# A change to a kernel

A Trainium2 kernel in Tile. Each change is traced through the code before it is run; then its result is given, and at the end why.

## The inputs

From the reference program:

~~~python
D_MODEL = 2048
BATCH = 1
SEQ = 1024
DEPTH = 1
D_MIX = D_MODEL
D_GMLP = D_MIX // 2
D_LRU = D_MIX - D_GMLP
CHUNK = 128
GMLP_HEAD_DIM = 128
N_GMLP_HEADS = D_GMLP // GMLP_HEAD_DIM
LRU_BLOCK = 128
N_LRU_BLOCKS = D_LRU // LRU_BLOCK
CONV_WIDTH = 4
LRU_C = 8.0
D_PLE = 256
EPS = 1e-6
D_IN_PROJ = 3 * D_GMLP + 2 * D_LRU
kernel_name = "hymba_gmlp_rglru_sandwich_ple"
_first_inputs = setup_inputs
_narrow_inputs = setup_inputs
~~~

The reference program's inputs, by name, type and shape:

~~~text
x: float32 [1, 1024, 2048]
p: float32 [1, 1, 1024, 256]
pre_g: float32 [1, 2048]
w_in: float32 [1, 2048, 5120]
gmlp_ln_g: float32 [1, 1024]
gmlp_ln_b: float32 [1, 1024]
gmlp_ws: float32 [1, 8, 128, 128]
gmlp_bs: float32 [1, 8, 128]
conv_w: float32 [1, 4, 1, 1024]
conv_b: float32 [1, 1024]
w_a: float32 [1, 8, 128, 128]
b_a: float32 [1, 8, 128]
w_x: float32 [1, 8, 128, 128]
b_x: float32 [1, 8, 128]
lam: float32 [1, 1024]
gmlp_out_g: float32 [1, 1024]
lru_out_g: float32 [1, 1024]
w_out: float32 [1, 2048, 2048]
post_g: float32 [1, 2048]
w_pe: float32 [1, 256, 2048]
w_pg: float32 [1, 2048, 2048]
~~~

## The kernel

This version passes the check below. Parts that the changes do not touch are left out, as marked.

~~~python
from contextlib import ExitStack
import concourse.bass as bass
import concourse.tile as tile
from concourse import mybir
from concourse.masks import make_identity
from concourse._compat import with_exitstack
F32 = mybir.dt.float32
F32R = mybir.dt.float32r
AF = mybir.ActivationFunctionType
ALU = mybir.AluOpType
P = 128
T = 1024
D = 2048
TH = 512
NH = 8
NC = 4
EPS = 1e-6
N_RAW = 5
N_HL = 3
N_ACT = 32
N_LD = 4
N_H = 8
_COLS = [("pre_g", 16), ("ln_g", 8), ("ln_b", 8), ("conv_w", 32), ("conv_b", 8), ("b_a", 8),
         ("b_x", 8), ("lam", 8), ("gmlp_out_g", 8), ("lru_out_g", 8), ("post_g", 16)]
_OFF = {}
_n = 0
for _name, _w in _COLS:
    _OFF[_name] = _n
    _n += _w
# ... lines 30 to 38 stand in the diff
def block_kernel(ctx: ExitStack, tc: tile.TileContext, xq, pT, w_v, w_l1, w_l2, w_u1, w_u2, w_o1, w_o2, w_g1,
                 w_g2, w_e, wsT, w_ax, cols, bs, outq):
    nc = tc.nc
    cpool = ctx.enter_context(tc.tile_pool(name="const", bufs=1))
    pool = ctx.enter_context(tc.tile_pool(name="work", bufs=1))
    zp = ctx.enter_context(tc.tile_pool(name="zp", bufs=8, space=bass.MemoryType.PSUM))
    dpool = ctx.enter_context(tc.tile_pool(name="spill", bufs=1, space=bass.MemoryType.DRAM))
    HALF = [slice(0, TH), slice(TH, T)]
    load, store = nc.sync, nc.scalar
    def dram(name, *shape):
        return dpool.tile(list(shape), F32, name=name)
    def quarters(name):
# ... lines 51 to 57 stand in the diff
    ones_r = cpool.tile([P, P], F32R, name="ones_r")
    ones = ones_r.bitcast(F32)
    ident = cpool.tile([P, P], F32, name="ident")
    def col(name, i):
        o = _OFF[name] + i
        return cv[:, o:o + 1]
    def t_raw():
        return pool.tile([P, T], F32, tag="raw", bufs=N_RAW, name="w_raw")
    def t_act(name, dtype=F32, shape=(P, 2, TH)):
        return pool.tile(list(shape), dtype, tag="act", bufs=N_ACT, name=name)
    def t_ld(name, shape=(P, 2, TH), dtype=F32):
        return pool.tile(list(shape), dtype, tag="ld", bufs=N_LD, name=name)
    def t_h(name):
        return pool.tile([P, TH], F32, tag="h", bufs=N_H, name=name)
    def psum(name="z"):
        return zp.tile([P, TH], F32, tag="z", name=name)
    def sub(out, a, b, engine=None):
        (engine or nc.vector).tensor_tensor(out=out, in0=a, in1=b, op=ALU.subtract)
    def add(out, a, b, engine=None):
        (engine or nc.vector).tensor_tensor(out=out, in0=a, in1=b, op=ALU.add)
    def mul(out, a, b, engine=None):
        (engine or nc.vector).tensor_tensor(out=out, in0=a, in1=b, op=ALU.mult)
    def copy(out, src):
        nc.scalar.activation(out=out, in_=src, func=AF.Copy)
    def split(hi, lo, src):
        copy(hi, src)
        sub(lo, src, hi.bitcast(F32))
# ... lines 85 to 94 left out
        ps = psum("g")
# ... lines 96 to 103 left out
    def spread(src, dst):
# ... lines 105 to 108 left out
        for r in (hi, lo):
            dgs.append(pool.tile([P, 4, P], F32R, tag="h", bufs=N_H, name="diag"))
# ... lines 111 to 113 left out
        ps = psum("g")
# ... lines 115 to 118 left out
    def add_sq(acc, src, first, tmp=None):
        if first:
            nc.scalar.activation(out=acc, in_=src, func=AF.Square)
        else:
            tmp = t_h("sq") if tmp is None else tmp
            nc.scalar.activation(out=tmp, in_=src, func=AF.Square)
            add(acc, acc, tmp, nc.gpsimd)
    smalls = {}
    def norm(accs, n, s, j, wait):
        yield wait
        small = cpool.tile([P, 4], F32, tag="small", bufs=4, name="small")
        smalls[j] = small
        rms_small(accs, n, small)
        yield 1
# ... lines 133 to 139 stand in the diff
            tc.add_manual_dep(ins.ins, marks[-1].ins.name,
                              mybir.DependencyInfo(mybir.DependencyClass.Sync, mybir.DependencyReason.DATA),
                              reason="load_late")
    def spawn(task):
        wait(task, [0, task])
    def wait(task, entry):
        n = next(task, None)
        if n is not None:
            entry[0] = n
            tasks.append(entry)
    def tick():
        for entry in tasks[:]:
            entry[0] -= 1
            if entry[0] <= 0 and entry in tasks:
                tasks.remove(entry)
                wait(entry[1], entry)
    def has(d, j):
        while j not in d:
            assert tasks, j
            print("forced", j, len(marks))
            tick()
        return d[j]
# ... lines 162 to 168 stand in the diff
        while n < len(steps):
            for m in range(0 if n == 0 else n + W_AHEAD, n + W_AHEAD + 1):
                if m < len(steps):
                    steps[m].hl = steps[m].prep()
            tick()
            for m in range(n, min(n + A_AHEAD + 1, len(steps))):
                if m - n <= steps[m].lead:
# ... lines 176 to 182 stand in the diff
            if steps[n].post is not None:
                steps[n].post()
            n += 1
        while tasks:
            tick()
    def weights(src, start=False):
        raw = t_raw()
        if start:
            for c in HALF:
                load.dma_start(out=raw[:, c], in_=src[:, c])
        else:
            load.dma_start(out=raw, in_=src)
        return raw
    def heads(raw, start=False):
        hl = pool.tile([P, 2, T], F32R, tag="hl", bufs=N_HL, name="w_hl")
        for c in HALF if start else (slice(0, T),):
# ... lines 199 to 208 stand in the diff
            self.made[v, c] = a
        def again(self, d, c):
            t = t_ld("t")
            load_late(t, d[c])
            return t
# ... lines 214 to 239 stand in the diff
                self.put("T4", c, x21)
        def calls(self, v, cs):
            return [lambda v=v, c=c: self.make(v, c) for c in cs]
# ... lines 243 to 249 stand in the diff
            m = 8 // self.n
            def mm(hl):
                pss = get()
                for i in range(m):
                    kp = j * m + i
                    a = [x[:, kp % 2] for x in self.acts.made[v, kp // 2]]
                    for n, (w, x) in enumerate(((0, 0), (1, 0), (0, 1))):
                        for u, ps in enumerate(pss):
                            o = (i * self.n + u) * P
                            ins = nc.tensor.matmul(ps, lhsT=hl[:, w, o:o + P], rhs=a[x],
# ... lines 260 to 263 left out
            return Step(prep, mm, (lambda: [f() for f in post]) if post else None,
                        self.acts.calls(v, range(j * m // 2, (j * m + m + 1) // 2)))
        def bank(self):
            pss = []
            def get():
                if not pss:
                    pss.extend(psum() for _ in range(self.n))
                return pss
# ... lines 272 to 355 stand in the diff
        def p2(self, u, ps):
            self.t[u] = t_h("c11")
            copy(self.t[u], ps)
        def p1(self, u, ps):
            t = self.t[u]
            add(t, t, ps)
            self.done(self.at + u, t)
        def put(self, k, u, ps):
            t = t_h(k)
            copy(t, ps)
            store.dma_start(out=self.d[self.at + u][k], in_=t)
        def u2(self, u, ps):
            self.put("u2", u, ps)
        def u4(self, u, ps):
            self.put("u4", u, ps)
    class Last2:
        def __init__(self, d, at, n, done):
# ... lines 373 to 381 stand in the diff
            self.done(self.at + u, 3, t)
        def p74(self, u, ps):
            t = self.t[u, "u2"]
            add(t, t, ps)
            self.done(self.at + u, 2, t)
        def p3(self, u, ps):
# ... lines 388 to 394 stand in the diff
    store.dma_start(out=cv, in_=cols)
    make_identity(nc, ident)
    nc.vector.tensor_scalar(out=ones_r, in0=ident, scalar1=0.0, scalar2=1.0, op0=ALU.mult, op1=ALU.add)
    cs = cpool.tile([P, 8], F32, name="cs")
    ncs = cpool.tile([P, 8], F32, name="ncs")
    def softplus8():
# ... lines 401 to 447 left out
    def v_pass(j, n):
        pss = []
        def mm(i, c, hl, a):
            if not pss:
                pss.extend(psum() for _ in range(4))
            for e in range(2):
                for m, (x, w) in enumerate(((0, 0), (0, 1), (1, 0))):
                    for b, ps in enumerate(pss):
                        ins = nc.tensor.matmul(ps, lhsT=a[x][:, e, b * P:(b + 1) * P],
                                               rhs=hl[:, w, e * TH:(e + 1) * TH],
                                               start=(i, c, e, m) == (0, 0, 0, 0),
                                               stop=(i, c, e, m) == (1, NC - 1, 1, 2))
                        if (e, m, b) == (0, 0, 0):
                            marks.append(ins)
        def out(b):
            has(rb, j)
            t = t_h("v")
            nc.scalar.activation(out=t, in_=pss[b], func=AF.Gelu_apprx_tanh, scale=smalls[j][:, b:b + 1])
            nc.vector.bn_stats(out=st[:, 4 * j + b, n], in_=t)
            store.dma_start(out=v_d[4 * j + b][:, n], in_=t)
# ... lines 468 to 471 left out
        for i, c in order:
            first = (j, n, i, c) == (0, 0, 0, 0)
            a = []
            def acts(i=i, c=c, a=a):
# ... lines 476 to 481 left out
                elif j == 0:
                    load_x(2 * i + 1, c)
            def post(i=i, c=c):
                if (i, c) == order[-1]:
                    if n == 0:
                        spawn(norm([accx[j][:, 0], accx[j][:, 1]], D, rb, j, 1))
                    spawn(finish())
# ... lines 489 to 496 stand in the diff
        x = xr.pop((q, c))
        for e in range(2):
            nc.vector.scalar_tensor_tensor(out=t[:, e], in0=x[:, e],
                                           scalar=col("pre_g", 8 * (q // 2) + 2 * c + e),
# ... lines 501 to 517 stand in the diff
        ws = t_ld("ws", (P, NH, P))
        load_late(ws, wsT)
        for h in range(NH):
            nc.gpsimd.affine_select(out=ws[:, h], in_=ws[:, h], compare_op=ALU.is_ge, fill=0.0,
                                    base=0, pattern=[[1, P]], channel_multiplier=-1)
        mb = t_ld("mb", (P, NH, P))
        load_late(mb, bs.broadcast_to([P, NH * P]).rearrange("p (h t) -> p h t", h=NH))
# ... lines 525 to 546 left out
        for j in range(2):
            for h in range(NH):
# ... lines 549 to 553 left out
                m = t_h("m")
                nc.vector.scalar_tensor_tensor(
                    out=m.rearrange("p (c t) -> p c t", c=4), in0=ps.rearrange("p (c t) -> p c t", c=4),
                    scalar=col("ln_g", h), in1=mb[:, h].unsqueeze(1).broadcast_to([P, 4, P]),
                    op0=ALU.mult, op1=ALU.add)
# ... lines 559 to 567 stand in the diff
    class Lru:
        def __init__(self, b):
            self.b = b
        def load(self):
            b = self.b
            if b == 0:
                new_acc("b")
            self.xb, self.g = t_act("xb"), t_act("gb")
            load_late(self.xb[:, 0], l_d[b]["c11"])
            load_late(self.xb[:, 1], l_d[b]["u4"])
            load_late(self.g[:, 0], l_d[b]["u2"])
            wg = cpool.tile([P, 2 * P], F32, tag="wg", bufs=1, name="wg")
            load_late(wg, w_ax[b])
            self.wgs = cpool.tile([P, 2, 2 * P], F32R, tag="wgs", bufs=1, name="wgs")
            split(self.wgs[:, 0], self.wgs[:, 1], wg)
        def p7(self, u, ps):
            add(self.g[:, 1], self.xb[:, 1], ps)
        def p74(self, u, ps):
            add(self.g[:, 0], self.g[:, 0], ps)
        def p3(self, u, ps):
            add(self.xb[:, 1], self.xb[:, 1], ps)
            spawn(self.rest())
        def rest(self):
            b, g = self.b, self.g.rearrange("p a b -> p (a b)")
            xb = self.xb.rearrange("p a b -> p (a b)")
            xc = t_act("xc", shape=(P, T))
            cw = [col("conv_w", 4 * b + j) for j in range(4)]
            nc.vector.tensor_scalar(out=xc, in0=xb, scalar1=cw[3], scalar2=col("conv_b", b),
                                    op0=ALU.mult, op1=ALU.add)
            for j in (2, 1, 0):
                n = 3 - j
                nc.vector.scalar_tensor_tensor(out=xc[:, n:], in0=xb[:, :T - n], scalar=cw[j],
# ... lines 600 to 606 stand in the diff
                pss = [psum("g") for _ in HALF]
                for m, (w, x) in enumerate(((wh, xch), (wh, xcl), (wl, xch))):
                    for ps, s in zip(pss, HALF):
                        nc.tensor.matmul(ps, lhsT=w, rhs=x[:, s], start=m == 0, stop=m == 2)
                for ps, s in zip(pss, HALF):
                    nc.scalar.activation(out=dst[:, s], in_=ps, func=AF.Sigmoid, bias=col(bias, b))
            th, q = t_act("th", shape=(P, T)), t_act("q", shape=(P, T))
# ... lines 614 to 628 left out
            if b == NH - 1:
                for j, c in enumerate(HALF):
                    spawn(norm([acc["b"][:, c]], D // 2, s_b, j, 2))
    s_b, s_a, s_o = {}, {}, {}
    def put_u(h, k):
        def f(u, ps):
            t = t_h(k)
            copy(t, ps)
            store.dma_start(out=u_d[h][k], in_=t)
        return f
# ... lines 639 to 663 stand in the diff
            mul(g, g, u)
            mul(m, m, g)
# ... lines 666 to 700 stand in the diff
        normed.add((q, c))
        load_late(t, y_d[q][c])
        i, j = q // 2, q % 2
        s = has(s_b if i else s_a, j)
        for e in range(2):
            nc.vector.scalar_tensor_tensor(out=t[:, e], in0=t[:, e],
                                           scalar=col("lru_out_g" if i else "gmlp_out_g", 2 * c + e),
                                           in1=s, op0=ALU.mult, op1=ALU.mult)
# ... lines 709 to 740 stand in the diff
            t = t_ld("p")
# ... lines 742 to 816 stand in the diff
    import concourse.bacc as bacc
    from concourse.bass_utils import run_bass_kernel_spmd
    f = {k: np.asarray(v) for k, v in inputs.items()}
    def units(n1, n2, k1, k2, sizes):
        tiles = []
        at = 0
        for n in sizes:
# ... lines 824 to 836 left out
    u, v, ga, xb, gb = (w_in[:, 1024 * i:1024 * (i + 1)] for i in range(5))
# ... lines 838 to 841 left out
    o_n = (w_out[:, :1024], w_out[:, 1024:], 0, 1024)
    g_n = (w_pg[:, :1024], w_pg[:, 1024:], 0, 1024)
    cols = {
# ... lines 845 to 850 left out
        "b_x": f["b_x"][0].T,
        "lam": f["lam"][0].reshape(8, P).T,
        "gmlp_out_g": f["gmlp_out_g"][0].reshape(8, P).T,
        "lru_out_g": f["lru_out_g"][0].reshape(8, P).T,
        "post_g": f["post_g"][0].reshape(16, P).T,
    }
    arrays = {
# ... lines 858 to 872 stand in the diff
        "bs": f["gmlp_bs"][0].reshape(1, NH * P),
    }
    arrays = {k: np.ascontiguousarray(v) for k, v in arrays.items()}
    nc = bacc.Bacc("TRN2", target_bir_lowering=False, num_devices=1, dynamic_dma_scratch_size=1024)
    args = [nc.dram_tensor(k, v.shape, mybir.dt.from_np(v.dtype), kind="ExternalInput").ap()
            for k, v in arrays.items()]
    args.append(nc.dram_tensor("outq", (4, NH, P, TH), F32, kind="ExternalOutput").ap())
# ... lines 880 to 884 left out
~~~

## The check

Each version is built for the chip and then run in the instruction-level simulator with its race detector on. The run must end, and the outputs must be finite and agree with the reference within bounds. A version can fail by a data race, a semaphore race, a deadlock, NaN or inf, wrong values, a read of memory that it has not written, or a refusal by the build. The simulator fills memory that was never written with NaN and refuses most reads of bytes that still belong to an earlier tile. Tile gives a tile its slot at its first write; tiles of one tag take their slots in the order in which the code first writes them, while other ready work may be reordered; a deadlock over slots is found when the kernel is built. The race detector takes semaphore waits and drains, with what follows from them, as order. Queue order serves between TensorE's matmuls and transposes, except in the row-tile case below; on another engine it does not order a compute instruction's write after an earlier compute instruction's read, whatever the distance. It also counts as data races, when nothing orders them, two engines on one PSUM bank and 32-partition quadrant, reads included; two matmuls from different row tiles of one tiling mode into one bank and quadrant; and two Pool instructions in which different Q7 cores both read or both write the same 16 partitions, the cores being counted from each operand's start partition. A wait on an engine's compute instruction covers its earlier compute instructions. Most reads of SBUF or PSUM bytes last written under another tensor's name are refused, padding included.

## Change 1, to the kernel above

~~~diff
--- before.py
+++ after.py
@@ -30,9 +30,11 @@
 NCOL = _n
 TWOS = (2, 2, 2, 2)
 ONES = (1,) * 8
-SET2 = (2, 1, 1, 1, 1, 2)
-SET2_END = (2, 1, 1, 1, 1, 1, 1)
 PAIRS = ((2, 2), (2, 2))
+SETS = ((2, 2), (1,), (1,), (2,))
+SET1 = (2, 2, 1, 1, 2)
+B1 = (2, 2, 2, 1, 1)
+B2 = (2, 1, 1, 2, 2)
 W_AHEAD = 2
 A_AHEAD = 3
 @with_exitstack
@@ -51,7 +53,6 @@
         return [[dram(f"{name}{q}_{c}", P, 2, TH) for c in range(NC)] for q in range(4)]
     xn_d, y_d, yn_d, o_d, h_d = (quarters(n) for n in ("xn", "y", "yn", "o", "h"))
     m_d = [[dram(f"m{h}_{j}", P, TH) for j in range(2)] for h in range(NH)]
-    pe_d = [dram(f"pe{u}", P, 4, TH) for u in range(NH)]
     def parts(name, n, names):
         return [{k: dram(f"{name}{u}_{k}", P, TH) for k in names} for u in range(n)]
     cv = cpool.tile([P, NCOL], F32, name="cv")
@@ -133,7 +134,7 @@
         dst = pool.tile([P, TH], F32, tag="s", bufs=4, name="s")
         yield from spread(small, dst)
         s[j] = dst
-    marks, steps, tasks = [], [], []
+    marks, steps, tasks, early = [], [], [], {}
     def load_late(out, src):
         ins = load.dma_start(out=out, in_=src)
         if marks:
@@ -162,7 +163,7 @@
     class Step:
         def __init__(self, prep, mm, post=None, acts=()):
             self.prep, self.mm, self.post, self.acts = prep, mm, post, list(acts)
-            self.hl, self.now, self.lead = None, [], A_AHEAD
+            self.hl, self.lead = None, A_AHEAD
             steps.append(self)
     def issue():
         n = 0
@@ -176,7 +177,7 @@
                     for f in steps[m].acts:
                         f()
                     steps[m].acts = ()
-            for f in steps[n].now:
+            for f in early.get(n, ()):
                 f()
             steps[n].mm(steps[n].hl)
             steps[n].hl = None
@@ -199,10 +200,10 @@
             split(hl[:, 0, c], hl[:, 1, c], raw[:, c])
         return hl
     class Acts:
-        def __init__(self, name, fetch, t2_d=None, t1_d=None, made_t=False):
-            self.fetch, self.made, self.made_t = fetch, {}, made_t
-            self.t2_d = t2_d or [dram(f"{name}t2_{c}", P, 2, TH) for c in range(NC)]
-            self.t1_d = t1_d
+        def __init__(self, name, fetch, t_d=None, made_t=False, wide=None, apart=False):
+            self.fetch, self.made, self.made_t, self.apart = fetch, {}, made_t, apart
+            self.wide, self.keep_t1 = wide or t_ld, True
+            self.t1_d, self.t2_d = t_d or [[dram(f"{name}t{n}_{c}", P, 2, TH) for c in range(NC)] for n in (1, 2)]
         def put(self, v, c, src):
             a = t_act("a" + v + "h", F32R), t_act("a" + v + "l", F32R)
             split(a[0], a[1], src)
@@ -214,26 +215,27 @@
         def make(self, v, c):
             if (v, c) in self.made:
                 return
-            if v in ("11", "21"):
-                self.put(v, c, self.fetch({"11": 0, "21": 2}[v], c))
+            if v in ("11", "12", "21") or v == "22" and self.apart:
+                self.put(v, c, self.fetch({"11": 0, "12": 1, "21": 2, "22": 3}[v], c))
+            elif v in ("T1", "T2") and self.made_t:
+                self.put(v, c, self.again(self.t2_d if v == "T2" else self.t1_d, c))
             elif v in ("T1", "T2"):
-                if self.made_t:
-                    self.put(v, c, self.again(self.t2_d if v == "T2" else self.t1_d, c))
-                    return
-                x11, x12 = self.fetch(0, c), self.fetch(1, c)
+                x11, x12 = self.fetch(0, c), self.fetch(1, c, self.wide)
                 sub(x11, x12, x11)
-                x22 = self.fetch(3, c)
-                sub(x22, x22, x11)
-                store.dma_start(out=self.t2_d[c], in_=x22)
-                self.put("T2", c, x22)
-                if self.t1_d is not None:
+                x22 = self.fetch(3, c, self.wide)
+                t2 = t_ld("t2")
+                sub(t2, x22, x11)
+                store.dma_start(out=self.t2_d[c], in_=t2)
+                self.put("T2", c, t2)
+                if self.keep_t1:
                     store.dma_start(out=self.t1_d[c], in_=x11)
                 self.put("T1", c, x11)
             elif v in ("T3", "22"):
                 x12, x22 = self.fetch(1, c), self.fetch(3, c)
                 sub(x12, x22, x12)
                 self.put("T3", c, x12)
-                self.put("22", c, x22)
+                if not self.apart:
+                    self.put("22", c, x22)
             else:
                 x21, t2 = self.fetch(2, c), self.again(self.t2_d, c)
                 sub(x21, x21, t2)
@@ -243,7 +245,7 @@
     class Group:
         def __init__(self, w, n, acts):
             self.w, self.n, self.acts = w, n, acts
-            self.raws = {}
+            self.raws, self.keep, self.s_d = {}, False, None
         def raw(self, q, j):
             return weights(self.w[j, q])
         def step(self, get, v, j, prep, fresh=True, post=None):
@@ -272,84 +274,134 @@
             return get
         def each(self, f, get, last):
             return [lambda u=u: f(u, get()[u]) for u in range(self.n)] if last else []
-        def set1a(self, p1, p2):
+        def set1a(self, p2):
             tiles, end = range(self.n), self.n - 1
             pb = self.bank()
-            self.pa = self.bank()
             for j in tiles:
                 self.step(pb, "21", j, lambda j=j: heads(self.raw(1, j)), True, self.each(p2, pb, j == end))
+        def set1b(self, p1):
+            tiles, end = range(self.n), self.n - 1
+            self.pa = self.bank()
+            def prep(j):
+                raw = self.raw(0, j)
+                if self.keep:
+                    self.raws[0, j] = raw
+                return heads(raw)
             for j in tiles:
-                self.step(self.pa, "11", j, lambda j=j: heads(self.raw(0, j)), True,
+                self.step(self.pa, "11", j, lambda j=j: prep(j), True,
                           self.each(p1, self.pa, j == end))
-        def set1b(self, u2, u4):
-            tiles, end, s1 = range(self.n), self.n - 1, {}
-            def prep_t2(j):
-                a21, a22, a11 = self.raw(2, j), self.raw(3, j), self.raw(0, j)
+        def set1c(self, u2):
+            tiles, end = range(self.n), self.n - 1
+            def prep(j):
+                a11 = self.raws.pop((0, j)) if self.keep else self.raw(0, j)
+                a21, a22 = self.raw(2, j), self.raw(3, j)
                 add(a21, a21, a22)
                 sub(a22, a21, a11)
-                s1[j] = a21
+                if self.s_d is None:
+                    self.raws["s1", j] = a21
+                else:
+                    store.dma_start(out=self.s_d[j], in_=a21)
                 return heads(a22)
             for j in tiles:
-                self.step(self.pa, "T2", j, lambda j=j: prep_t2(j), False, self.each(u2, self.pa, j == end))
+                self.step(self.pa, "T2", j, lambda j=j: prep(j), False, self.each(u2, self.pa, j == end))
+        def set1d(self, u4):
+            tiles, end = range(self.n), self.n - 1
+            def prep(j):
+                return heads(self.raws.pop(("s1", j)) if self.s_d is None else weights(self.s_d[j]))
             for j in tiles:
-                self.step(self.pa, "T1", j, lambda j=j: heads(s1.pop(j)), False,
-                          self.each(u4, self.pa, j == end))
-        def set2(self, p7, p74, p3, late=False):
-            tiles, r = range(self.n), self.raws
-            end = self.n - 1
-            pa, pb = self.bank(), self.bank()
+                self.step(self.pa, "T1", j, lambda j=j: prep(j), False, self.each(u4, self.pa, j == end))
+        def plain(self, v1, v2, second, done):
+            tiles, end = range(self.n), self.n - 1
+            banks = self.bank(), self.bank()
             first = len(steps)
-            def prep_t3(j):
+            for m, (v, k) in enumerate(((v1, second), (v2, 1 - second))):
+                for i in range(2):
+                    for j in tiles:
+                        self.step(banks[i], v, j, lambda q=2 * i + k, j=j: heads(self.raw(q, j)), m == 0,
+                                  self.each(lambda u, ps, i=i: done(i, u, ps), banks[i], m and j == end))
+            return steps[first:]
+        def set2(self, p7, p74, p3, late=True):
+            first = len(steps)
+            self.set2_7(p7)
+            if not late:
+                self.set2_4(p74, False)
+            self.set2_3(p3, late)
+            if late:
+                self.set2_4(p74, True)
+            return steps[first:]
+        def set2_7(self, p7):
+            tiles, end = range(self.n), self.n - 1
+            self.pa = self.bank()
+            def prep(j):
                 a11, a21 = self.raw(0, j), self.raw(2, j)
                 sub(a11, a11, a21)
-                r["s3", j] = a11
+                self.raws["s3", j] = a11
                 return heads(a11)
-            def prep_22(j):
-                a12 = self.raw(1, j)
+            for j in tiles:
+                self.step(self.pa, "T3", j, lambda j=j: prep(j), True, self.each(p7, self.pa, j == end))
+        def s4(self, j, a22):
+            a12 = self.raw(1, j)
+            sub(a12, a12, a22, nc.gpsimd)
+            add(a12, a12, self.raws.pop(("s3", j)))
+            return a12
+        def set2_4(self, p74, late):
+            tiles, end = range(self.n), self.n - 1
+            def prep(j):
                 if late:
-                    r["22", j] = self.raw(3, j)
-                a22 = r["22", j] if late else r.pop(("22", j))
-                sub(a12, a12, a22, nc.gpsimd)
-                add(a12, a12, r.pop(("s3", j)))
-                return heads(a12)
-            def prep_t4(j):
+                    return heads(self.raws.pop(("22", j)))
+                a22 = self.raw(3, j)
+                if self.s_d is None:
+                    self.raws["22", j] = a22
+                else:
+                    store.dma_start(out=self.s_d[j], in_=self.s4(j, a22))
+                return heads(a22)
+            for j in tiles:
+                self.step(self.pa, "T4", j, lambda j=j: prep(j), False, self.each(p74, self.pa, j == end))
+        def set2_3(self, p3, late):
+            tiles, end = range(self.n), self.n - 1
+            pb = self.bank()
+            def prep(j):
                 if late:
-                    return heads(r.pop(("22", j)))
-                r["22", j] = self.raw(3, j)
-                return heads(r["22", j])
-            def t4():
-                for j in tiles:
-                    self.step(pa, "T4", j, lambda j=j: prep_t4(j), False, self.each(p74, pa, j == end))
+                    self.raws["22", j] = self.raw(3, j)
+                    return heads(self.s4(j, self.raws["22", j]))
+                if self.s_d is None:
+                    return heads(self.s4(j, self.raws.pop(("22", j))))
+                return heads(weights(self.s_d[j]))
             for j in tiles:
-                self.step(pa, "T3", j, lambda j=j: prep_t3(j), True, self.each(p7, pa, j == end))
-            if not late:
-                t4()
-            for j in tiles:
-                self.step(pb, "22", j, lambda j=j: prep_22(j), True, self.each(p3, pb, j == end))
-            if late:
-                t4()
-            return steps[first:]
+                self.step(pb, "22", j, lambda j=j: prep(j), True, self.each(p3, pb, j == end))
     def groups(w, sizes, acts):
         at = 0
         for n in sizes:
             yield at, Group(w[at:at + n], n, acts)
             at += n
-    def set1(w, sets, acts, make):
-        at = 0
+    sums = [0]
+    def sum_places(n):
+        sums[0] += 1
+        return [dram(f"s{sums[0]}_{j}", P, T) for j in range(n)]
+    def set1(w, at, sets, acts, make, early_half=False):
         for sizes in sets:
-            first, both = len(steps), []
+            both = []
             for n in sizes:
                 both.append((Group(w[at:at + n], n, acts), make(at, n)))
+                both[-1][0].keep = sizes == (1,)
                 at += n
             for g, f in both:
-                g.set1a(f.p1, f.p2)
+                g.set1a(f.p2)
             for g, f in both:
-                g.set1b(f.u2, f.u4)
-        return steps[first:]
-    def ahead(some, calls):
-        n = -(-len(calls) // len(some))
-        for i, s in enumerate(some):
-            s.now.extend(calls[i * n:(i + 1) * n])
+                g.set1b(f.p1)
+            if early_half and sizes is sets[-1]:
+                for g, f in both:
+                    g.s_d = sum_places(g.n)
+                    g.set1c(f.u2)
+                for g, f in both:
+                    g.set1d(f.u4)
+            else:
+                for g, f in both:
+                    g.set1c(f.u2)
+                    g.set1d(f.u4)
+    def ahead(at, calls):
+        for i, f in enumerate(calls):
+            early.setdefault(at[i * len(at) // len(calls)], []).append(f)
     class First1:
         def __init__(self, d, at, done):
             self.d, self.at, self.done, self.t = d, at, done, {}
@@ -373,9 +425,10 @@
             self.d, self.at, self.n, self.done, self.t = d, at, n, done, {}
         def load(self):
             for u in range(self.n):
-                for k in ("u4", "u2"):
-                    self.t[u, k] = t_h(k)
-                    load_late(self.t[u, k], self.d[self.at + u][k])
+                t = t_act("u42")
+                for i, k in enumerate(("u4", "u2")):
+                    self.t[u, k] = t[:, i]
+                    load_late(t[:, i], self.d[self.at + u][k])
         def p7(self, u, ps):
             t = t_h("c22")
             add(t, self.t[u, "u4"], ps)
@@ -388,7 +441,7 @@
             t = self.t[u, "u4"]
             add(t, t, ps)
             self.done(self.at + u, 1, t)
-        def run(self, group, late=False):
+        def run(self, group, late=True):
             some = group.set2(self.p7, self.p74, self.p3, late)
             some[0].acts.append(self.load)
             return some
@@ -489,8 +542,8 @@
             Step(lambda i=i, c=c, first=first: heads(weights(w_v[c, 2 * n + i], first), first),
                  lambda hl, i=i, c=c, a=a: mm(i, c, hl, a), post, [acts])
         return steps[-len(order):]
-    def fetch_x(q, c):
-        t = t_ld("xn")
+    def fetch_x(q, c, new=t_ld):
+        t = new("xn")
         if (q, c) not in xr:
             load_late(t, xn_d[q][c])
             return t
@@ -501,17 +554,18 @@
                                            in1=has(rb, q % 2), op0=ALU.mult, op1=ALU.mult)
         store.dma_start(out=xn_d[q][c], in_=t)
         return t
-    xt1_d = [dram(f"xt1_{c}", P, 2, TH) for c in range(NC)]
-    ax1 = Acts("x", fetch_x, t1_d=xt1_d)
+    ax1 = Acts("x", fetch_x)
     v_pass(0, 0)
     v_pass(0, 1)
     v_pass(1, 0)
-    some = v_pass(1, 1)
-    some[0].acts.append(softplus8)
-    ahead(some, ax1.calls("11", range(NC)) + ax1.calls("21", range(NC)))
+    first = len(steps)
+    v_pass(1, 1)
+    steps[first].acts.append(softplus8)
+    ahead(range(first, first + 8), ax1.calls("21", range(NC)) + ax1.calls("11", range(NC)))
+    first = len(steps)
     l_d = parts("l", NH, ("c11", "u2", "u4"))
     u_d = parts("u", NH, ("p7", "p74", "p3"))
-    some = set1(w_l1, PAIRS, ax1, lambda at, n: First1(
+    set1(w_l1, 0, SETS, ax1, lambda at, n: First1(
         l_d, at, lambda u, t: store.dma_start(out=l_d[u]["c11"], in_=t)))
     def mixing():
         yield 1
@@ -559,9 +613,11 @@
                 store.dma_start(out=m_d[h][j], in_=m)
                 if h % 2:
                     yield 1
-    ax2 = Acts("x", fetch_x, t2_d=ax1.t2_d)
-    some[7].now.append(lambda: spawn(mixing()))
-    ahead(some[8:], [f for c in range(NC) for f in ax2.calls("T3", [c]) + ax2.calls("22", [c])])
+    ax2 = Acts("x", fetch_x, (ax1.t1_d, ax1.t2_d))
+    ahead(range(first, first + 8, 2), ax1.calls("T2", range(NC)))
+    first = len(steps) - 8
+    ahead([first], [lambda: spawn(mixing())])
+    ahead(range(first + 2, first + 8), ax2.calls("T3", range(NC)))
     acc = {}
     def new_acc(name):
         acc[name] = pool.tile([P, T], F32, tag="acc", bufs=1, name=name)
@@ -600,7 +656,7 @@
                                                in1=xc[:, n:], op0=ALU.mult, op1=ALU.add)
             xch, xcl = t_act("xch", F32R, (P, T)), t_act("xcl", F32R, (P, T))
             split(xch, xcl, xc)
-            yield 3
+            yield 4
             r, i = t_act("r", shape=(P, T)), t_act("i", shape=(P, T))
             for n, (dst, bias) in enumerate(((r, "b_a"), (i, "b_x"))):
                 wh, wl = self.wgs[:, 0, n * P:(n + 1) * P], self.wgs[:, 1, n * P:(n + 1) * P]
@@ -639,25 +695,32 @@
     for at in range(NH + 1):
         if at < NH:
             l = Lru(at)
-            some = Group(w_l2[at:at + 1], 1, ax2).set2(l.p7, l.p74, l.p3, late=at == 0)
+            some = Group(w_l2[at:at + 1], 1, ax2).set2(l.p7, l.p74, l.p3)
             some[0].acts.append(l.load)
         if at > 0:
             some = Group(w_u2[at - 1:at], 1, ax2).set2(*(put_u(at - 1, k) for k in ("p7", "p74", "p3")))
-    ax3 = Acts("x", fetch_x, t2_d=ax1.t2_d, t1_d=xt1_d, made_t=True)
-    ahead(some[1:], ax3.calls("11", range(NC)))
+    ax3 = Acts("x", fetch_x, (ax1.t1_d, ax1.t2_d), made_t=True)
+    ahead(range(len(steps) - 2, len(steps)), ax3.calls("21", range(NC)))
     class LastU:
         def __init__(self, at, n):
             self.at, self.n, self.t = at, n, {}
         def load(self, j):
             for n in range(self.n):
                 h = self.at + n
-                for k in ("p3", "p7") if j else ("p74",):
-                    self.t[n, k] = t_h(k)
-                    load_late(self.t[n, k], u_d[h][k])
-                self.t[n, j] = t_h("m")
-                load_late(self.t[n, j], m_d[h][j])
-        def gated(self, n, j, u, g):
-            h, m = self.at + n, self.t.pop((n, j))
+                if j:
+                    t = t_act("p37")
+                    self.t[n, 1, "u"], self.t[n, 1, "g"] = t[:, 0], t[:, 1]
+                    load_late(t[:, 0], u_d[h]["p3"])
+                    load_late(t[:, 1], u_d[h]["p7"])
+                    self.t[n, 1, "m"] = t_h("m")
+                else:
+                    t = t_act("p74m")
+                    self.t[n, 0, "g"], self.t[n, 0, "m"] = t[:, 0], t[:, 1]
+                    load_late(t[:, 0], u_d[h]["p74"])
+                load_late(self.t[n, j, "m"], m_d[h][j])
+        def gated(self, n, j):
+            h = self.at + n
+            m, u, g = (self.t.pop((n, j, k)) for k in ("m", "u", "g"))
             nc.scalar.activation(out=u, in_=u, func=AF.Gelu_apprx_tanh)
             mul(m, m, u)
             nc.scalar.activation(out=u, in_=g, func=AF.Sigmoid)
@@ -666,35 +729,43 @@
             store.dma_start(out=y_d[j][h // 2][:, h % 2], in_=m)
             if (h, j) == (0, 0):
                 new_acc("a")
-            add_sq(acc["a"][:, HALF[j]], m, h == 0, u)
+            if self.at < NH - 4:
+                add_sq(acc["a"][:, HALF[j]], m, h == 0, u)
+                return
+            nc.scalar.activation(out=u, in_=m, func=AF.Square)
+            if h < NH - 2:
+                add(acc["a"][:, HALF[j]], acc["a"][:, HALF[j]], u)
+                return
+            squares_a[j].append(u)
             if h == NH - 1:
-                spawn(norm([acc["a"][:, HALF[j]]], D // 2, s_a, j, 1))
+                spawn(norm([acc["a"][:, HALF[j]], *squares_a[j]], D // 2, s_a, j, 1))
         def p2(self, n, ps):
-            self.t[n] = t_h("u0")
-            copy(self.t[n], ps)
+            self.t[n, 0, "u"] = t_h("u0")
+            copy(self.t[n, 0, "u"], ps)
         def p1(self, n, ps):
-            add(self.t[n], self.t[n], ps)
+            add(self.t[n, 0, "u"], self.t[n, 0, "u"], ps)
         def u2(self, n, ps):
-            g = self.t.pop((n, "p74"))
+            g = self.t[n, 0, "g"]
             add(g, g, ps)
-            self.gated(n, 0, self.t.pop(n), g)
+            self.gated(n, 0)
         def u4(self, n, ps):
-            u1, g1 = self.t.pop((n, "p3")), self.t.pop((n, "p7"))
-            add(g1, g1, ps)
-            add(u1, u1, ps)
-            self.gated(n, 1, u1, g1)
+            u, g = self.t[n, 1, "u"], self.t[n, 1, "g"]
+            add(g, g, ps)
+            add(u, u, ps)
+            self.gated(n, 1)
+    squares_a = {0: [], 1: []}
     lasts = []
     def last_u(at, n):
         lasts.append(LastU(at, n))
         return lasts[-1]
     first = len(steps)
-    some = set1(w_u1, ((2, 2), (2,), (2,)), ax3, last_u)
-    for l, n in zip(lasts, (8, 12, 20, 28)):
-        for j in range(2):
-            steps[first + n + 2 * j].acts.append(lambda l=l, j=j: l.load(j))
+    set1(w_u1, 0, PAIRS, ax3, last_u, True)
+    for l, ns in zip(lasts, ((8, 10), (12, 14), (24, 28), (26, 30))):
+        for j, n in enumerate(ns):
+            steps[first + n].acts.append(lambda l=l, j=j: l.load(j))
     normed = set()
-    def fetch_y(q, c):
-        t = t_ld("y")
+    def fetch_y(q, c, new=t_ld):
+        t = new("y")
         if (q, c) in normed:
             load_late(t, yn_d[q][c])
             return t
@@ -709,32 +780,84 @@
         store.dma_start(out=yn_d[q][c], in_=t)
         return t
     o_u = parts("ou", NH, ("u2", "u4"))
-    started = set()
-    def done_o(u, q, t, last=None):
+    started, squares = set(), {0: [], 1: []}
+    def done_o(u, q, t):
         store.dma_start(out=o_d[q][u // 2][:, u % 2], in_=t)
         j = q % 2
-        if last is not None:
+        if u >= NH - 2 and q > 0:
             sq = t_h("sq")
             nc.scalar.activation(out=sq, in_=t, func=AF.Square)
-            last.setdefault(j, []).append(sq)
-            if len(last[j]) == (2, 4)[j]:
-                spawn(norm([acc["o"][:, HALF[j]], *last[j]], D, s_o, j, 1))
+            squares[j].append(sq)
+            if len(squares[j]) == (2, 4)[j]:
+                spawn(norm([acc["o"][:, HALF[j]], *squares[j]], D, s_o, j, 1))
             return
-        if j not in started and not started:
+        if not started:
             new_acc("o")
         add_sq(acc["o"][:, HALF[j]], t, j not in started)
         started.add(j)
-    ay1 = Acts("y", fetch_y)
-    ahead(some[2:6], ay1.calls("21", range(NC)))
+    def plain_o(j):
+        def done(i, u, ps):
+            t = t_h("o")
+            copy(t, ps)
+            done_o(u, 2 * i + j, t)
+        return done
+    ay1 = Acts("y", fetch_y, wide=t_act)
     first = len(steps)
-    some = set1(w_o1, PAIRS, ay1, lambda at, n: First1(o_u, at, lambda u, t: done_o(u, 0, t)))
-    steps[first + 2].lead = 2
-    ay2 = Acts("y", fetch_y, t2_d=ay1.t2_d)
-    ahead(some[8:], [f for c in range(NC) for f in ay2.calls("T3", [c]) + ay2.calls("22", [c])])
-    last_sq = {}
-    for at, g in groups(w_o2, SET2, ay2):
-        last = last_sq if at + g.n == NH else None
-        some = Last2(o_u, at, g.n, lambda u, q, t, last=last: done_o(u, q, t, last)).run(g, at == 0)
+    ahead(range(first - 4, first), ay1.calls("21", range(NC)))
+    Group(w_o1[0:2], 2, ay1).plain("21", "11", 1, plain_o(0))
+    ahead(range(first + 4, first + 12, 2), ay1.calls("T2", range(NC)))
+    set1(w_o1, 2, SETS[:-1], ay1, lambda at, n: First1(o_u, at, lambda u, t: done_o(u, 0, t)))
+    ay2 = Acts("y", fetch_y, (ay1.t1_d, ay1.t2_d), apart=True)
+    first = len(steps)
+    ahead(range(first - 3, first - 1), ay2.calls("22", range(NC)))
+    ahead(range(first - 1, first + 1), ay2.calls("12", range(NC)))
+    Group(w_o1[0:2], 2, ay2).plain("22", "12", 1, plain_o(1))
+    ahead(range(first + 1, first + 8), ay2.calls("T3", range(NC)) + ay2.calls("T4", range(NC)))
+    for at in (2, 3):
+        Last2(o_u, at, 1, done_o).run(Group(w_o2[at:at + 1], 1, ay2))
+    both = [(Group(w_o2[at:at + 2], 2, ay2), Last2(o_u, at, 2, done_o)) for at in (4, 6)]
+    for g, f in both:
+        n = len(steps)
+        g.s_d = sum_places(2)
+        g.set2_7(f.p7)
+        g.set2_4(f.p74, False)
+        steps[n].acts.append(f.load)
+    for g, f in both:
+        g.set2_3(f.p3, False)
+    normed_h = set()
+    def fetch_h(q, c, new=t_ld):
+        t = new("h")
+        if (q, c) in normed_h:
+            load_late(t, h_d[q][c])
+            return t
+        normed_h.add((q, c))
+        i, j = q // 2, q % 2
+        load_late(t, o_d[q][c])
+        x = t_act("x2")
+        load_late(x, xq[q, c])
+        for e in range(2):
+            nc.vector.scalar_tensor_tensor(out=t[:, e], in0=t[:, e],
+                                           scalar=col("post_g", 8 * i + 2 * c + e),
+                                           in1=has(s_o, j), op0=ALU.mult, op1=ALU.mult)
+        add(t, t, x)
+        store.dma_start(out=h_d[q][c], in_=t)
+        return t
+    z_u = parts("zu", NH, ("c11", "c21", "u2", "u4"))
+    def put_z(u, k, t):
+        store.dma_start(out=z_u[u][k], in_=t)
+    def plain_z(i, u, ps):
+        t = t_h("z")
+        copy(t, ps)
+        put_z(u, ("c11", "c21")[i], t)
+    ah1 = Acts("h", fetch_h, wide=t_act)
+    ah1.keep_t1 = False
+    first = len(steps)
+    ahead(range(first - 2, first + 4), ah1.calls("21", range(NC)) + ah1.calls("11", range(NC)))
+    Group(w_g1[0:2], 2, ah1).plain("21", "11", 1, plain_z)
+    steps[first].lead = 2
+    ahead(range(first + 4, first + 14, 2), ah1.calls("T2", range(NC)))
+    set1(w_g1, 2, SETS[:-1], ah1, lambda at, n: First1(z_u, at, lambda u, t: put_z(u, "c11", t)))
+    ah2 = Acts("h", fetch_h, (ah1.t1_d, ah1.t2_d), apart=True)
     pa = []
     def make_p():
         for k in range(2):
@@ -742,75 +865,73 @@
             load_late(t, pT[k].rearrange("p (j t) -> p j t", j=2))
             pa.append((t_act("pah", F32R), t_act("pal", F32R)))
             split(pa[k][0], pa[k][1], t)
-    some[0].acts.append(make_p)
+    class OutZ(Last2):
+        def __init__(self, at, n):
+            Last2.__init__(self, z_u, at, n, lambda u, q, t: self.out(u - at, q, t))
+            self.h, self.hl, self.e = {}, {}, {}
+        def load_e(self):
+            if not pa:
+                make_p()
+            for u in range(self.n):
+                raw = t_raw()
+                load_late(raw[:, 0:TH], w_e[self.at + u])
+                self.hl[u] = t_act("we", F32R)
+                split(self.hl[u][:, 0], self.hl[u][:, 1], raw[:, 0:TH])
+        def load_h(self, *ks):
+            for u in range(self.n):
+                at = self.at + u
+                for i in range(2):
+                    t = t_ld("hz") if self.n == 1 else t_act("hz")
+                    for j in range(2):
+                        load_late(t[:, j], h_d[2 * i + j][at // 2][:, at % 2])
+                        self.h[u, 2 * i + j] = t[:, j]
+                for k in ks:
+                    self.t[u, k] = t_h(k)
+                    load_late(self.t[u, k], z_u[at][k])
+        def product_e(self, q):
+            i, j = q // 2, q % 2
+            for u in range(self.n):
+                ps = self.e[u, q] = psum("e")
+                for k in range(2):
+                    o = (2 * i + k) * P
+                    for n, (w, x) in enumerate(((0, 0), (1, 0), (0, 1))):
+                        nc.tensor.matmul(ps, lhsT=self.hl[u][:, w, o:o + P], rhs=pa[k][x][:, j],
+                                         start=k == 0 and n == 0, stop=k == 1 and n == 2)
+        def out(self, u, q, t, z=None):
+            nc.scalar.activation(out=t, in_=t if z is None else z, func=AF.Sigmoid)
+            mul(t, t, self.e.pop((u, q)))
+            add(t, t, self.h.pop((u, q)))
+            store.dma_start(out=outq[q, self.at + u], in_=t)
+        def old(self, q, k):
+            self.product_e(q)
+            for u in range(self.n):
+                self.out(u, q, self.t.pop((u, k)))
+        def beside(self, step, f):
+            mm = step.mm
+            step.mm = lambda hl: (f(), mm(hl))
+        def run(self, group):
+            some, n = group.set2(self.p7, self.p74, self.p3), self.n
+            some[0].acts.extend((self.load, self.load_e))
+            some[n - 1].acts.append(lambda: self.load_h("c11"))
+            for i, q in enumerate((3, 1, 2)):
+                self.beside(some[(i + 1) * n - 1], lambda q=q: self.product_e(q))
+            self.beside(some[n], lambda: self.old(0, "c11"))
+        def plain(self, i, u, ps):
+            self.out(u, 2 * i + 1, t_h("z"), ps)
     first = len(steps)
-    def mm_e(n, hl):
-        for b in (2 * n, 2 * n + 1):
-            pss = [psum(), psum()]
-            for k in range(2):
-                o = ((b % 4) * 2 + k) * P
-                for i, (w, x) in enumerate(((0, 0), (1, 0), (0, 1))):
-                    for j, ps in enumerate(pss):
-                        ins = nc.tensor.matmul(ps, lhsT=hl[:, w, o:o + P], rhs=pa[k][x][:, j],
-                                               start=k == 0 and i == 0, stop=k == 1 and i == 2)
-                        if (b, k, i, j) == (2 * n, 0, 0, 0):
-                            marks.append(ins)
-            for j, ps in enumerate(pss):
-                t = t_h("pe")
-                copy(t, ps)
-                store.dma_start(out=pe_d[b % 8][:, 2 * (b // 8) + j], in_=t)
-    we = {}
-    def prep_e(n):
-        if n % 2 == 0:
-            we[0] = heads(weights(w_e[n // 2]))
-        return we[0]
-    for n in range(8):
-        Step(lambda n=n: prep_e(n), lambda hl, n=n: mm_e(n, hl))
-    some = steps[first:]
-    normed_h = set()
-    def fetch_h(q, c):
-        t = t_ld("h")
-        if (q, c) in normed_h:
-            load_late(t, h_d[q][c])
-            return t
-        normed_h.add((q, c))
-        i, j = q // 2, q % 2
-        load_late(t, o_d[q][c])
-        for e in range(2):
-            x = t_h("x2")
-            load_late(x, xq[q, c][:, e])
-            nc.vector.scalar_tensor_tensor(out=t[:, e], in0=t[:, e],
-                                           scalar=col("post_g", 8 * i + 2 * c + e),
-                                           in1=has(s_o, j), op0=ALU.mult, op1=ALU.mult)
-            add(t[:, e], t[:, e], x)
-        store.dma_start(out=h_d[q][c], in_=t)
-        return t
-    z_u = parts("zu", NH, ("u2", "u4"))
-    phs = {}
-    def load_ph(u, q):
-        ph = phs[u, q] = t_ld("ph")
-        load_late(ph[:, 0], pe_d[u][:, q])
-        load_late(ph[:, 1], h_d[q][u // 2][:, u % 2])
-    def done_z(u, q, t):
-        ph = phs.pop((u, q))
-        nc.scalar.activation(out=t, in_=t, func=AF.Sigmoid)
-        mul(t, t, ph[:, 0])
-        add(t, t, ph[:, 1])
-        store.dma_start(out=outq[q, u], in_=t)
-    def ph_calls(at, n, q):
-        return [lambda u=u: load_ph(u, q) for u in range(at, at + n)]
-    ah1 = Acts("h", fetch_h)
-    ahead(some[4:], ah1.calls("21", range(NC)) + ah1.calls("11", range(NC)))
-    first = len(steps)
-    some = set1(w_g1, PAIRS, ah1, lambda at, n: First1(z_u, at, lambda u, t: done_z(u, 0, t)))
-    for at, n in ((0, 3), (2, 7), (4, 19), (6, 23)):
-        steps[first + n].acts.extend(ph_calls(at, 2, 0))
-    ah2 = Acts("h", fetch_h, t2_d=ah1.t2_d)
-    ahead(some[8:], [f for c in range(NC) for f in ah2.calls("T3", [c]) + ah2.calls("22", [c])])
-    for at, g in groups(w_g2, SET2_END, ah2):
-        some = Last2(z_u, at, g.n, done_z).run(g, at == 0)
-        for i, q in enumerate((3, 1, 2) if at == 0 else (3, 2, 1)):
-            some[(i + 1) * g.n - 1].acts.extend(ph_calls(at, g.n, q))
+    ahead(range(first - 3, first - 1), ah2.calls("12", range(NC)))
+    ahead(range(first - 1, first + 1), ah2.calls("22", range(NC)))
+    z = OutZ(0, 2)
+    some = Group(w_g1[0:2], 2, ah2).plain("12", "22", 0, z.plain)
+    some[2].acts.append(z.load_e)
+    some[3].acts.append(lambda: z.load_h("c11", "c21"))
+    z.beside(some[4], lambda: z.old(0, "c11"))
+    z.beside(some[5], lambda: z.product_e(1))
+    z.beside(some[6], lambda: z.old(2, "c21"))
+    z.beside(some[7], lambda: z.product_e(3))
+    ahead(range(first + 2, first + 9), ah2.calls("T3", range(NC)) + ah2.calls("T4", range(NC)))
+    for at in range(2, NH):
+        OutZ(at, 1).run(Group(w_g2[at:at + 1], 1, ah2))
     issue()
 def kernel(**inputs):
     import numpy as np
@@ -858,15 +979,15 @@
         "xq": f["x"][0].T.reshape(2, 4, 2, P, 2, TH).transpose(0, 4, 1, 3, 2, 5).reshape(4, 4, P, 2, TH),
         "pT": f["p"][0, 0].T.reshape(2, P, T),
         "w_v": np.stack(wv),
-        "w_l1": units(xb, gb, 0, 1024, TWOS),
+        "w_l1": units(xb, gb, 0, 1024, SET1),
         "w_l2": units(xb, gb, 0, 1024, ONES),
         "w_u1": units(u, ga, 0, 1024, TWOS),
         "w_u2": units(u, ga, 0, 1024, ONES),
-        "w_o1": units(*o_n, TWOS),
-        "w_o2": units(*o_n, SET2),
-        "w_g1": units(*g_n, TWOS),
-        "w_g2": units(*g_n, SET2_END),
-        "w_e": f["w_pe"][0].reshape(2, P, 4, 4, P).transpose(2, 1, 3, 0, 4).reshape(4, P, T),
+        "w_o1": units(*o_n, B1),
+        "w_o2": units(*o_n, B2),
+        "w_g1": units(*g_n, B1),
+        "w_g2": units(*g_n, ONES),
+        "w_e": f["w_pe"][0].reshape(2, P, 2, NH, P).transpose(3, 1, 2, 0, 4).reshape(NH, P, TH),
         "wsT": f["gmlp_ws"][0].transpose(2, 0, 1),
         "w_ax": np.concatenate([f["w_a"][0], f["w_x"][0]], axis=2),
         "cols": np.concatenate([cols[n] for n, _ in _COLS], axis=1),
~~~

### Trace

1. The hunks in order.
 - Constants: SETS, SET1, B1 and B2 replace SET2 and SET2_END. `pe_d` goes.
 - `early` replaces `Step.now`.
 - `Acts`: the pair `t_d`, `wide`, `apart`, `keep_t1`; a separate `t2` tile in tag "ld".
 - `Group`: set1a to set1d, `plain`, set2_7, set2_4 and set2_3; `s_d` in DRAM; raws kept in tag "raw" (5 slots).
 - `set1`: `early_half`. `ahead`: now step numbers.
 - `Last2.load`: tiles move from tag "h" to tag "act" (32 slots).
 - `fetch_x`: `new`. Order of the x activations; place of `mixing`.
 - Lru: `yield 3` becomes `yield 4`, and all its groups run with late=True.
 - `LastU`: `p74m` and `p37` move from tag "h" to tag "act"; squares kept aside; u1 sets become PAIRS.
 - Output projection and gate: `plain` groups, `OutZ`, products with `w_e` in PSUM beside the steps.
 - Host: packing sizes.

2. Do the packings fit the groups? SET1 is (2,2,1,1,2), as are SETS flattened. B1 is (2,2,2,1,1): `w_o1[0:2]` plain, then (2,2),(1,),(1,) from 2. B2 is (2,1,1,2,2): at 2, 3, 4 and 6 the groups are 1, 1, 2, 2. `w_g2` uses ONES from 2 on. These agree.

3. Is `plain` right? With ("21","11",1), i=0 multiplies q=1 by x21 and then q=0 by x11, so the bank holds c11; i=1 uses q=3 and q=2, c21. `done_o(u, 2 * i + j, t)` names quarters 0 and 2. With ("12","22",0), k is 0 and then 1, giving c12 and c22 as quarters 1 and 3. Right.

4. Does `s4` keep its value? a12 - a22 + (a11 - a21), the same sum as the removed `prep_22`. In the pairs with `s_d`, the raws held at once are s3 for two j, a22 and a12, four of five. For set1c with n=2, one s1 is held beside a11, a21 and a22: four. The raws close.

5. Tag "ld" in `make("T2")` with wide=t_ld: x11, x12, x22 and t2 are four tiles of four slots. No further ld tile is needed before x12 and x22 are read. That closes for the four x calls taken alone.

6. Tag "act" in the first set of L1. Each version makes `t_act("a" + v + "h", F32R), t_act("a" + v + "l", F32R)` for four chunks: 8 slots. 21, 11, T2 and T1 are 32 slots, exactly N_ACT. First1 uses tag "h" only, so nothing else is needed there once the x tiles are read. The T3 and 22 tiles at first+2 to first+6 of the last set follow the matmuls that free 21, 11 and T2.

7. Tag "act" with `yield 4`. Lru 0's p3 runs after its second step, so its gates come at the tick of step 5 (counted from Lru 0), after Lru 1's xc, xch and xcl at the end of step 4. Beside the 24 slots of T3, 22 and T4 stand gb0, gb1, xc0, xch0, xcl0, xc1, xch1 and xcl1: full. r0 and i0 can take the slots of xch0 and xcl0, which need only the gate matmuls. th0 and q0 can take those of xch1 and xcl1 after Lru 1's gate matmuls, which need no later act tile. Tight, but no cycle follows from the printed lines; lines 614 to 628 are left out.

8. Tag "act" in u1. `set1(w_u1, 0, PAIRS, ax3, last_u, True)` has 32 steps. First pair set: 21 at 0 to 3, 11 at 4 to 7, then T2 at 8 and 9, T1 at 10 and 11 for the first group, T2 at 12 and 13, T1 at 14 and 15 for the second. Second pair set: 21 at 16 to 19, 11 at 20 to 23, T2 at 24 to 27, T1 at 28 to 31. `mm` reads `self.acts.made[v, kp // 2]`, the same tiles in both sets, so 21's 8 tiles live until step 19 and 11's 8 until step 23. In code order all four versions are live together: 32 slots.
 To this the diff adds `t = t_act("p74m")` and `t = t_act("p37")`, one per unit. Is there room?

9. The order of first writes. With lead 3, acts of step m run at step m-3, and the LastU load is appended behind the makes.
 - 21 and 11: 16 slots.
 - n=5 (m=8): T2 chunks 0 and 1, 4 slots (20); then load(0), two p74m (22).
 - n=6 (m=9): T2 chunks 2 and 3, 4 slots (26).
 - n=7 (m=10): T1 chunks 0 and 1, 4 slots (30); then load(1), two p37 (32).
 - n=8 (m=11): T1 chunks 2 and 3, 4 more wanted.
 - n=9 (m=12): p74m of the second group, two more, behind those in the tag's order.
 With made_t, T1 and T2 are made separately, so this order holds.

10. Which slots can return? The two p74m are last used in `gated(n, 0)`, after step 9, which needs T2 only. They return, and T1 chunk 2 (h and l) takes them. T1 chunk 3 needs two more. The p37 tiles are last used in `u4`, which runs after step 11 (j == end). Step 11 has m = 4 and kp 4 to 7, so it reads T1 chunks 2 and 3. Chunk 3 waits for p37, p37 for step 11, step 11 for chunk 3.

11. Could other ready work free a slot instead, since the scheduler may run later matmuls first? T2 and T1 chunks 0 and 1 are read again in the second pair set, so only 21 could come free early, by steps 16 to 19. These need weights in tag "hl", N_HL = 3, taken in code order. Step 11's hl is held, as its matmul is stuck. Steps 12 and 13 can run on T2. Then `u2` of the second group does `add(g, g, ps)` with g in its p74m, whose first write stands behind T1 chunk 3 in tag "act": stuck. Step 14 accumulates into the same `pa` banks that this add must read first, so it is stuck and holds a second hl; step 15, on the same banks and needing T1 chunk 3, holds the third. Step 16 gets no hl, so 21 is never freed. The cycle has no exit.

12. Remaining places. Before the change LastU took its tiles from tag "h", so u1 needed just the 32 act slots. The OutZ banks in the plain group (four banks plus two per product) fit eight: `product_e(1)` precedes step 5, whose post reads it, and `product_e(3)` precedes step 7. The DRAM places `s{n}_{j}` are stored by set1c before set1d loads them under the same name.

13. Weighing: numbers and operands found sound. The fault met first is step 10's: tag "act" has 32 slots, in code order the four versions take all of them, and p37 stands in front of T1 chunk 3 while waiting for the step that reads it. It does not depend on timing, and since slots are settled at build time the build should find the cycle. The forecast is a deadlock over slots.

Verdict before the run: it deadlocks (chance of passing: 6 in 100).

### Result

The version passed the check.

## Why change 1 passed

A near version deadlocked:

~~~text
DeadlockException: Deadlock detected!
Tile c22_8661 (needed by I-8662, InstTensorTensor from kernel.py::78) is waiting for a slot of tag 'h' of pool 'work' (bufs=8); all of that tag's slots are held by u2_8471, u2_8475, u2_8631, u2_8635, u4_8469, u4_8473, u4_8629, u4_8633.
Tile w_hl_8790 (needed by I-8791, InstActivation from kernel.py::82) is waiting for a slot of tag 'hl' of pool 'work' (bufs=3); all of that tag's slots are held by w_hl_8590, w_hl_8626, w_hl_8754.
Tile w_raw_9059 (needed by I-9060, InstDMACopy from kernel.py::194) is waiting for a slot of tag 'raw' of pool 'work' (bufs=5); all of that tag's slots are held by w_raw_8783, w_raw_8827, w_raw_8879, w_raw_8925, w_raw_8983.
[cut]
~~~

From that version to this one (the hunks that bear on the fault; 5 others are left out):

~~~diff
--- before.py
+++ after.py
@@ -425,7 +426,8 @@
         def load(self):
             for u in range(self.n):
-                for k in ("u4", "u2"):
-                    self.t[u, k] = t_h(k)
-                    load_late(self.t[u, k], self.d[self.at + u][k])
+                t = t_act("u42")
+                for i, k in enumerate(("u4", "u2")):
+                    self.t[u, k] = t[:, i]
+                    load_late(t[:, i], self.d[self.at + u][k])
         def p7(self, u, ps):
             t = t_h("c22")
~~~

The near version's message shows tag 'h' with all 8 slots held by four `u2` and four `u4` tiles while `c22_8661` waits. Two interleaved groups of two units each load four. `c22` is the first group's: the second group's load stands just before that post, and the numbers from `u2_8635` to `c22_8661` leave room for one load and one step's 24 matmuls. `t = t_h("c22")` in `p7` then has no slot, while `u4` is held until `p3` in the later `set2_3`, and the first group's `u2` until `p74`, whose T4 matmuls write the banks that this `add` must read first. Now `t = t_act("u42")` carries each pair, so 'h' stays free. T3, T4 and 22 hold 24 act slots and four `u42` make 28 of 32; the tiles of version "12" precede them and leave without needing them.

The u1 sets are the other tight place. `sizes is sets[-1]` compares identity, and CPython merges the equal constants in `PAIRS = ((2, 2), (2, 2))`, so likely both sets take the `early_half` branch (not run separately). Then T2 is at steps 8 to 11 and T1 at 12 to 15. T1 chunk 3 still stands behind `p37`, but only steps 13 and 15 are stuck. The third hl slot serves steps 16 to 18 on 21, and step 18 frees its chunks 0 and 1. The deciding rule, slots given in first-write order while other ready work may move, is the stated check's; no skill page is needed.

On a chip. No chip run of this version is shown, and a pass in the simulator leaves that open.

The trace in hindsight. Step 8 went wrong first. It placed "T1 at 10 and 11 for the first group" and took the first set as not the last, without testing `if early_half and sizes is sets[-1]:` as Python runs it: `is` on two equal constant tuples is most likely true for both sets. Steps 9 to 11 inherit the false order. With T2 at 8 to 11, the second group's `p74m` is requested before T1 chunks 2 and 3, takes the first group's returned slots, and its `u2` can finish; so step 14 runs and only steps 13 and 15 keep hl slots, not three steps. Step 11's "The cycle has no exit" therefore fails, and step 13's forecast with it.

Step 12 passed over the place the near run broke, `t = t_act("u42")` in `Last2.load`. Counting eight 'h' tiles for two interleaved groups would have shown what that line prevents.

To carry over. When a change interleaves groups that share slot tags, run its branch conditions as Python does, identity tests on equal constants included, before ordering first writes. Then count which steps truly hold the remaining slots before calling a wait a cycle.
